# A change to a kernel

A Trainium2 kernel in Tile for eight cores. Each change is traced through the code before it is run; then its result is given, and at the end why.

## The inputs

From the reference program:

~~~python
D_MODEL = 1024
BATCH = 1
SEQ = 512
DEPTH = 1
CHUNK = 64
EPS = 1e-6
A_HEADS = 8
A_DK = 128
A_DV = 256
CONV_W = 4
B_HEADS = 4
B_DK = 256
B_DV = 512
ROPE_BASE = 10000.0
D_FF = 4 * D_MODEL
A_QK = A_HEADS * A_DK
A_V = A_HEADS * A_DV
B_QK = B_HEADS * B_DK
B_V = B_HEADS * B_DV
IN_SIZES = (A_QK, A_QK, A_V, A_V, A_HEADS, A_HEADS, B_QK, B_QK, B_V, B_V, D_MODEL, D_MODEL)
D_IN = sum(IN_SIZES)
kernel_name = "hybrid_gdn_retention_sandwich_block"
_drawn_inputs = setup_float32
def setup_float32(seed: int = 0) -> dict:
    key = jax.random.key(0)
    ks = jax.random.split(key, 16)
    L = DEPTH
    def nrm(k, shape, fan_in):
        return jax.random.normal(k, shape, jnp.float32) * fan_in ** -0.5
    def gain(k, shape):
        return 1.0 + 0.05 * jax.random.normal(k, shape, jnp.float32)
    x = jax.random.normal(ks[0], (BATCH, SEQ, D_MODEL), jnp.float32)
    dt = jnp.exp(jax.random.uniform(ks[8], (L, A_HEADS), jnp.float32,
                                    minval=math.log(1e-3), maxval=math.log(1e-1)))
    dt_bias = dt + jnp.log(-jnp.expm1(-dt))
    a_log = jnp.log(jax.random.uniform(ks[9], (L, A_HEADS), jnp.float32, minval=1.0, maxval=16.0))
    return {
        "x": x,
        "norm_mix_pre": gain(ks[1], (L, D_MODEL)),
        "norm_mix_post": gain(ks[2], (L, D_MODEL)),
        "norm_mlp_pre": gain(ks[3], (L, D_MODEL)),
        "norm_mlp_post": gain(ks[4], (L, D_MODEL)),
        "w_in": nrm(ks[5], (L, D_MODEL, D_IN), D_MODEL),
        "conv_a": nrm(ks[6], (L, CONV_W, 2 * A_QK + A_V), CONV_W),
        "a_log": a_log,
        "dt_bias": dt_bias,
        "norm_a": gain(ks[7], (L, A_DV)),
        "norm_b": gain(ks[10], (L, B_V)),
        "w_br_a": nrm(ks[11], (L, A_V, D_MODEL), A_V),
        "w_br_b": nrm(ks[12], (L, B_V, D_MODEL), B_V),
        "w_out": nrm(ks[13], (L, D_MODEL, D_MODEL), D_MODEL),
        "w_up": nrm(ks[14], (L, D_MODEL, D_FF), D_MODEL),
        "w_down": nrm(ks[15], (L, D_FF, D_MODEL), D_FF),
    }
def setup_float32(seed=0):
    import zlib
    import numpy as np
    out = dict(_drawn_inputs(seed))
    spreads = {}
    factors = {}
    for name, (base, spread) in spreads.items():
        noise = np.random.default_rng([zlib.crc32(name.encode()), seed]).standard_normal(out[name].shape)
        drawn = base * np.exp(spread * noise) if base else spread * noise
        out[name] = __import__('jax').numpy.asarray(drawn.astype(out[name].dtype))
    for name, factor in factors.items():
        out[name] = (out[name] * factor).astype(out[name].dtype)
    return out
def setup_inputs():
    return {k: jnp.asarray(v).astype(jnp.bfloat16) for k, v in setup_float32(0).items()}
~~~

## The kernel

This version passes the check below. Parts that the changes do not touch are left out, as marked.

~~~python
import math
import ml_dtypes
import numpy as np
import concourse.bass as bass
from concourse import mybir
BF = mybir.dt.bfloat16
F32 = mybir.dt.float32
ACT = mybir.ActivationFunctionType
ALU = mybir.AluOpType
GROUP = [list(range(8))]
P = 128
T = 512
D = 1024
KT = 8
EPS = 1e-6
O_QA, O_KA, O_VA, O_ZA, O_BD = 0, 1024, 2048, 4096, 6144
# ... lines 17 to 57 left out
def kernel(tc, ins, outs):
# ... lines 59 to 65 left out
    head = nc.snap(pid // 2)
    qk_off = nc.snap((pid % 2) * 1024 + head * 256 + O_QB)
    with (
        tc.sbuf_pool(name="const", bufs=1) as cp,
        tc.sbuf_pool(name="wts", bufs=1) as wp,
        tc.sbuf_pool(name="act", bufs=1) as ap,
        tc.sbuf_pool(name="tmp", bufs=2) as tp,
        tc.psum_pool(name="pj", bufs=3) as pj,
        tc.psum_pool(name="sm", bufs=5) as sm,
    ):
        def table(name):
            return tc.keep_in_program_order(nc.scalar.preload_act_table_set(name))
        xin = ap.tile([P, 4, D], BF, name="xin", tag="ysa")
        idt = cp.tile([P, P], BF, name="idt")
        vst = cp.tile([52, P], BF, name="vst")
        vrow = lambda nm: ins[nm][0, :].rearrange("(a b) -> a b", b=P)
        nc.scalar.preload_act_table_set("natural_log_exp_and_others")
        for t in range(4):
            nc.sync.dma_start(out=xin[:, t, :], in_=ins["x"][0, t * P : (t + 1) * P, :])
# ... lines 85 to 87 left out
        ident = idt[:]
        adt = cp.tile([P, 2, 8], BF, name="adt")
        core = cp.tile([P, 16 + T], F32, name="core")
        sel, pairm, mask = core[:, 0:8], core[:, 8:16], core[:, 16:]
        cv = ins["conv_a"][0]
        nc.gpsimd.dma_start(out=vst[32:40, :], in_=cv[:, bass.ds(pid * 128, 1152)].rearrange("t (a b) -> t a b", b=P)[:, 0:9:8, :])
        nc.gpsimd.dma_start(out=vst[40:48, :], in_=cv[:, bass.ds(pid * 256 + 2048, 256)].rearrange("t (a b) -> t a b", b=P))
        win = ins["w_in"][0].rearrange("(k p) c -> p k c", p=P)
        def load_w(name, off, n):
            t = wp.tile([P, KT, n], BF, name=name, tag=name)
            nc.sync.dma_start(out=t[:], in_=win[:, :, bass.ds(off, n)])
            return t
        w_bd = wp.tile([P, KT, 16], BF, name="w_bd")
        nc.sync.dma_start(out=w_bd[:], in_=win[:, :, O_BD : O_BD + 16])
        w_ka = load_w("w_ka", pid * 128 + O_KA, 128)
        nc.sync.dma_start(out=adt[:, 0, :], in_=ins["a_log"][0:1, :].broadcast_to([P, 8]))
        nc.sync.dma_start(out=adt[:, 1, :], in_=ins["dt_bias"][0:1, :].broadcast_to([P, 8]))
        nc.sync.dma_start(out=vst[48:50, :], in_=vrow("norm_a"))
        nc.sync.dma_start(out=vst[50:52, :], in_=ins["norm_b"][0, bass.ds(pid * 256, 256)].rearrange("(a b) -> a b", b=P))
        nc.sync.dma_start(out=core[:], in_=d_core[bass.ds(pid, 1), :, :].rearrange("o p s -> (o p) s"))
# ... lines 108 to 115 left out
        w_va = load_w("w_va", pid * 256 + O_VA, 256)
        w_qk = load_w("w_qk", qk_off, 256)
        rot = cp.tile([P, 2 * T + P + 64], BF, name="rot")
        nc.sync.dma_start(out=rot[:], in_=d_bf[:, 10 * P :])
        fold = [rot[:, 2 * T + P + 32 * b : 2 * T + P + 32 * b + 32] for b in range(2)]
        cos, sin = rot[:, 0:T], rot[:, T : 2 * T]
        w_za = load_w("w_za", pid * 256 + O_ZA, 256)
# ... lines 123 to 126 left out
        xown = cp.tile([64, D], BF, name="xown")
        for hf in range(2):
            nc.sync.dma_start(out=xown[hf * 32 : hf * 32 + 32, :], in_=ins["x"][0, bass.ds(pid * 32 + hf * 256, 32), :])
        wq = cp.tile([P, 256], BF, name="wq")
        for q in range(4):
            nc.sync.dma_start(out=wq[32 * q : 32 * q + 32, :], in_=ins["norm_mlp_post"][0:1, q * 256 : (q + 1) * 256].broadcast_to([32, 256]))
        def load_rows(name, src, tag):
            t = wp.tile([P, 2, D], BF, name=name, tag=tag)
            nc.sync.dma_start(out=t[:], in_=src.rearrange("(k p) c -> p k c", p=P))
            return t
        w_bra = []
        for h in range(2):
            t = wp.tile([P, 1, D], BF, name=f"w_bra{h}", tag=("w_ka", "w_qa")[h])
            nc.sync.dma_start(out=t[:, 0, :], in_=ins["w_br_a"][0, h * P : (h + 1) * P, :])
# ... lines 141 to 146 stand in the diff
            nc.sync.dma_start(out=t[:], in_=ins["w_up"][0, :, h * 256 : (h + 1) * 256].rearrange("(k p) c -> p k c", p=P))
            w_up.append(t)
        w_dn = [load_rows(f"w_dn{h}", ins["w_down"][0, h * 256 : (h + 1) * 256, :], ("w_qk", "w_vb")[h]) for h in range(2)]
        ones_bf = cp.tile([P, P], BF, name="ones_bf")
        nc.vector.memset(ones_bf[:], 1.0)
        ones_f = cp.tile([P, P], F32, name="ones_f")
# ... lines 153 to 155 left out
        id4 = ident.unsqueeze(1).broadcast_to([P, 4, P])
        fc = cp.tile([P, 4 * P], F32, name="fc")
        nc.gpsimd.tensor_copy(fc[:, 0 : 2 * P], bf[:, 0 : 2 * P])
        nc.gpsimd.tensor_copy(fc[:, 2 * P : 3 * P], ident)
        nc.gpsimd.tensor_copy(fc[:, 3 * P :], rot[:, 2 * T : 2 * T + P])
# ... lines 161 to 164 left out
        v_mix_pre, v_mix_post, v_mlp_pre, v_mlp_post = (vec[:, 8 * i : 8 * i + 8] for i in range(4))
# ... lines 166 to 168 left out
        def rstd(dst, src, n):
            nc.scalar.activation(dst, src, ACT.Ln, bias=EPS, scale=1.0 / n)
            nc.scalar.activation(dst, dst, ACT.Exp, scale=-0.5)
        xnT = ap.tile([P, KT, T], BF, name="xnT", tag="xn")
        xps = {}
        def evac_x(h):
            c = slice(h * 256, h * 256 + 256)
            for jj in (0, 3, 1, 2):
                src = xps[h, jj]
                if jj == 0 or jj == 1 or (h == 1 and jj == 2):
                    nc.vector.tensor_tensor(xnT[:, 2 * jj : 2 * jj + 2, c], src[:], v_mix_pre[:, 2 * jj : 2 * jj + 2].unsqueeze(2).broadcast_to([P, 2, 256]), ALU.mult)
                else:
                    for i in range(2):
                        j = 2 * jj + i
                        nc.scalar.activation(xnT[:, j, c], src[:, i, :], ACT.Copy, scale=v_mix_pre[:, j : j + 1])
# ... lines 184 to 186 left out
        junk = [tp.tile([P, D], BF, name="junk", tag="rn") for _ in range(2)]
# ... lines 188 to 190 left out
        def x_add(t):
            nc.vector.tensor_tensor(ss[:, t, 0:1], ss[:, t, 0:1], ss[:, t, 1:2], ALU.add)
            rstd(rs[:, t : t + 1], ss[:, t, 0:1], D)
        def x_tile(t):
            nc.vector.tensor_scalar(dgx[:, t, :], ident, rs[:, t : t + 1], None, ALU.mult)
# ... lines 196 to 198 left out
        with tc.manual_schedule(engines=MANUAL):
            warm = sm.tile([P, P], F32, name="warm", tag="sm")
            for _ in range(36):
                nc.tensor.matmul(warm[:], ones_bf[:], ones_bf[:], start=True, stop=True)
            v0ps = pj.tile([P, 8], BF, name="v0ps", tag="pj")
# ... lines 204 to 206 left out
            for h in range(2):
                for jj in range(4):
                    late = h == 1 and jj > 0
                    xps[h, jj] = (pj if late else sm).tile([P, 2, 256], F32, name=f"xps{h}{jj}", tag="pj" if late else "sm")
# ... lines 211 to 214 left out
            nc.tensor.transpose(v0ps[:], vst[0:8, :], ident[0:8, 0:8])
# ... lines 216 to 223 left out
        def g_proj_half(ws, hf, done):
            ps = pj.tile([P, 2, 256], F32, name="ps", tag="pj")
# ... lines 226 to 232 left out
        def g_proj(w, c0, done):
            ps = pj.tile([P, T], F32, name="ps", tag="pj")
            for k in range(KT):
                nc.tensor.matmul(ps[:], w[:, k, c0 : c0 + P], xnT[:, k, :], start=(k == 0), stop=(k == KT - 1))
                if k in (1, 3, 5):
                    yield
            done(ps)
            yield
        clock = [0, 0]
        queue = []
        def defer(n, fn):
            clock[1] += 1
            queue.append((clock[0] + n, clock[1], fn))
# ... lines 246 to 252 left out
        def pump(n):
            for _ in range(n):
                flush()
                next(fill, None)
                clock[0] += 1
        def conv_taps(taps, eng):
            dg = tp.tile([P, 4, P], BF, name="cdg")
            for j in range(4):
                eng.tensor_scalar(dg[:, j, :], ident, taps[:, j : j + 1], None, ALU.mult)
            return dg
        def evac_raw(ps):
            raw = tp.tile([P, T + 4], BF, name="rawb")
            nc.vector.memset(raw[:, 0:4], 0.0)
            nc.scalar.copy(raw[:, 4:], ps[:])
            return raw
        def g_conv(raw, dg):
            acc = pj.tile([P, T], F32, name="ps", tag="pj")
            for j in range(4):
                nc.tensor.matmul(acc[:], dg[:, j, :], raw[:, j + 1 : j + 1 + T], start=(j == 0), stop=(j == 3))
                if j == 1:
                    yield
            e = tp.tile([P, T], F32, name="sil_e")
            nc.scalar.activation(e[:], acc[:], ACT.Tanh, scale=0.5)
            return acc, e
        def pool_conv(ps, w):
            acc = tp.tile([P, T], F32, name="vacc")
            tap = ap.tile([P, 3, T], BF, name="vtap")
            for j in range(3):
                nc.scalar.activation(tap[:, j, :], ps[:], ACT.Copy, scale=w[:, j : j + 1])
            nc.scalar.activation(acc[:], ps[:], ACT.Copy, scale=w[:, 3:4])
            for j in range(3):
                nc.gpsimd.tensor_tensor(acc[:, 3 - j :], acc[:, 3 - j :], tap[:, j, : T - 3 + j], ALU.add)
            return acc
        def tanh_half(acc):
            e = tp.tile([P, T], F32, name="sil_e")
            nc.scalar.activation(e[:], acc[:], ACT.Tanh, scale=0.5)
            return e
        def silu2(dst, acc, e):
            nc.vector.scalar_tensor_tensor(dst, e[:], 1.0, acc[:], ALU.add, ALU.mult)
        def l2_sq(src2):
            sq = tp.tile([P, T], BF, name="sq")
            nc.scalar.activation(sq[:], src2, ACT.Square, scale=0.5)
            return sq
        def l2_sum(sq):
            ps = sm.tile([P, 4], F32, name="l2s", tag="sm")
# ... lines 298 to 300 left out
            nc.vector.tensor_scalar(r[:], ps[:], EPS, None, ALU.add)
# ... lines 302 to 304 left out
        def l2_diag(r2, scale):
            dg = tp.tile([P, 4, P], BF, name="l2d")
            for n in range(4):
                nc.vector.tensor_scalar(dg[:, n, :], ident, r2[:, n : n + 1], 0.5 * scale, ALU.mult, ALU.mult)
            return dg
        def l2_mul(dst, src2, dg):
            pb = sm.tile([P, T], F32, name="l2b", tag="sm")
            nc.tensor.matmul(pb[:], ones_bf[:], dg[:].rearrange("p a b -> p (a b)"), start=True, stop=True)
            nc.vector.tensor_tensor(dst, src2, pb[:], ALU.mult)
        kT = ap.tile([P, T], BF, name="kT")
        qT = ap.tile([P, T], BF, name="qT")
        kc = ap.tile([P, T], BF, name="kc", tag="kc")
        qc = ap.tile([P, T], BF, name="qc", tag="qc")
        vT = ap.tile([P, 2, T], BF, name="vT")
        qe = ap.tile([P, T], BF, name="qe")
        at = ap.tile([P, 4, P], BF, name="at")
        vbe = ap.tile([P, 4, 256], BF, name="vbe")
        vb = ap.tile([P, 4, 256], BF, name="vb")
        gsB = ap.tile([P, 2, 2, 256], BF, name="gsB")
        gsA = ap.tile([P, 2, T], BF, name="gsA")
        gate = ap.tile([P, 2, 8, 2, 32], BF, name="gate", tag="qbT")
        gate_r = ap.tile([P, 2, 8, 2, 32], BF, name="gate_r")
        og = ap.tile([P, 4, 2, P], F32, name="og")
# ... lines 328 to 335 stand in the diff
        eT = ap.tile([P, T], F32, name="eT", tag="eT")
        hbeta = ap.tile([P, 4], F32, name="hbeta")
        ha = ap.tile([P, 2, 2, 256], BF, name="ha")
        hb = ap.tile([P, 2, 2, 256], BF, name="hb")
        hnab = cp.tile([P, 4], F32, name="hnab")
        def collective(stream, dst, src, **kw):
            with tc.collective(replica_groups=GROUP, shared_outs=[dst], sems=1, stream=stream) as cc:
                (recv,) = cc.sems
                inc = cc.remote_dma_broadcast_einops(dst, src, remote_sem=recv, **kw)
                cc.wait_inc(recv, inc, acquire=[dst])
        def filler():
            box = {}
            def gate_silu(dst):
                def fin(ps):
                    e = tp.tile([P, T], F32, name="sil_e")
                    nc.scalar.activation(e[:], ps[:], ACT.Tanh, scale=0.5)
                    def post():
                        silu2(dst, ps, e)
                    defer(2, post)
                return fin
            def conv_v(h):
                def fin(ps):
                    acc = pool_conv(ps, c_v[h])
                    box[h] = acc
                return fin
            def silu_v(h):
                box[2 + h] = tanh_half(box[h])
                defer(1, lambda: silu2(vT[:, h, :], box[h], box[2 + h]))
            yield from g_proj(w_qa, 0, lambda ps: box.update(q=evac_raw(ps)))
            yield from g_proj(w_va, 0, conv_v(0))
            acc, e = yield from g_conv(box["q"], taps["q"])
            defer(2, lambda: silu2(qc[:], acc, e))
            defer(3, lambda: box.update(sq=l2_sq(qc[:])))
            defer(5, lambda: box.update(r2=l2_sum(box["sq"])))
# ... lines 370 to 378 stand in the diff
            qk = ap.tile([P, 2, T], BF, name="qk")
            def rotary(i):
                m0, m1, op = ((cos, sin, ALU.subtract), (sin, cos, ALU.add))[i]
                a = tp.tile([P, T], BF, name="ra")
                b = tp.tile([P, T], BF, name="rb")
# ... lines 384 to 399 stand in the diff
                    nc.tensor.transpose(vtps[:, n, h * P : (h + 1) * P], vT[:, h, n * P : (n + 1) * P], ident)
            for u in range(2):
                for n in range(2 * u, 2 * u + 2):
# ... lines 403 to 409 stand in the diff
                nc.tensor.matmul(aps[:, n, :], kT[:, n * P : (n + 1) * P], qT[:, n * P : (n + 1) * P], start=True, stop=True)
            nc.vector.tensor_tensor(at[:], aps[:], dT[:], ALU.mult)
            defer(1, lambda: (nc.vector.tensor_tensor(qe[:], qT[:], eT[:], ALU.mult), done.add("at")))
            yield
            def vals(hf):
                for t in (2 * hf, 2 * hf + 1):
                    ps = pj.tile([P, 256], F32, name="psv", tag="pj")
                    for k in range(KT):
                        nc.tensor.matmul(ps[:], xnT[:, k, t * P : (t + 1) * P], w_vb[:, k, :], start=(k == 0), stop=(k == KT - 1))
                        if k == 3:
                            yield
                    nc.scalar.copy(vb[:, t, :], ps[:])
                    yield
            pT = {}
            def scores(hf):
                q1 = hf * 256 + 256
                for u in range(hf + 1):
                    ps = pj.tile([P, 2, 256], F32, name="ps", tag="pj")
                    for t in (2 * u, 2 * u + 1):
                        q0 = max(hf * 256, t * P)
                        for k in range(2):
                            nc.tensor.matmul(ps[:, t - 2 * u, 0 : q1 - q0], kq[:, 1, k, t * P : (t + 1) * P], kq[:, 0, k, q0:q1], start=(k == 0), stop=(k == 1))
                        pt = ap.tile([P, 256], BF, name=f"pT{hf}{t}")
                        nc.vector.tensor_tensor(pt[:, 0 : q1 - q0], ps[:, t - 2 * u, 0 : q1 - q0], mask[:, q0 - t * P : q1 - t * P], ALU.mult)
                        pT[hf, t] = pt
                    yield
            def attend(hf):
                q1 = hf * 256 + 256
                ps = pj.tile([P, 2, 256], F32, name="ps", tag="pj")
                for h in range(2):
                    for t in range(2 * hf + 2):
                        q0 = max(hf * 256, t * P)
                        nc.tensor.matmul(ps[:, h, q0 - hf * 256 :], vb[:, t, h * P : (h + 1) * P], pT[hf, t][:, 0 : q1 - q0], start=(t == 0), stop=(t == 2 * hf + 1), skip_group_check=True)
                sq = tp.tile([P, 2, 256], BF, name="sq")
                nc.scalar.activation(sq[:], ps[:], ACT.Square)
                for h in range(2):
                    nc.vector.scalar_tensor_tensor(hb[:, hf, h, :], ps[:, h, :], hnab[:, 2 + h : 3 + h], gsB[:, hf, h, :], ALU.mult, ALU.mult)
                yield
                ssb = sm.tile([P, 2], F32, name="ssb", tag="sm")
                for n in range(2):
                    for h in range(2):
                        nc.tensor.matmul(ssb[:, n : n + 1], sq[:, h, n * P : (n + 1) * P], ones_bf[:, 0:1], start=(h == 0), stop=(h == 1))
                ssb_s = ap.tile([P, 2], F32, name=f"ssb_s{hf}")
                nc.vector.tensor_copy(ssb_s[:], ssb[:])
                ssb_r = ap.tile([P, 8, 2], F32, name=f"ssb_r{hf}")
                collective(f"s{hf}", ssb_r[:], ssb_s[:], repeat="R p f -> S p R f")
                def rb_sum():
                    m = ap.tile([P, 2, 8], F32, name="ssb_m")
                    nc.vector.tensor_tensor(m[:], ssb_r[:].rearrange("p r n -> p n r"), pairm.unsqueeze(1).broadcast_to([P, 2, 8]), ALU.mult)
                    sb = ap.tile([P, 2], F32, name="ssb_p")
                    nc.vector.tensor_reduce(sb[:], m[:], mybir.AxisListType.X, ALU.add)
                    box["rb", hf] = pow_rstd(sb[:], 512.0, 2)
                def rb_mul():
# ... lines 463 to 471 stand in the diff
                    if hf == 1:
                        table("natural_log_exp_and_others")
                    defer(2, lambda: nc.vector.tensor_scalar(
                        gate[:, hf].rearrange("p s g t -> p g s t"), e[:].rearrange("p (g s t) -> p g s t", g=2, s=8), 0.5, 0.5, ALU.mult, ALU.add))
                    defer(2, lambda: collective(f"g{hf}", gate_r[:, hf].rearrange("p r g t -> p r (g t)"), gate[:, hf].rearrange("p s g t -> p s (g t)"), rearrange="R p S f -> S p R f"))
                return g_proj_half([(w_ga, 0), (w_gg, 0)], hf, fin)
# ... lines 478 to 484 stand in the diff
            yield from gate_b(0)
# ... lines 486 to 504 stand in the diff
                yield
        def pow_rstd(src, n, width):
            v = tp.tile([P, 4], F32, name="pw")
            nc.vector.tensor_scalar(v[:, 0:width], src, 1.0 / n, EPS, ALU.mult, ALU.add)
            w = tp.tile([P, 4], F32, name="pw2")
            nc.gpsimd.tensor_tensor(w[:, 0:width], v[:, 0:width], mhalf[:, 0:width], ALU.pow)
            return w
        def row_diag(w, width):
            dg = tp.tile([P, 4, P], BF, name="l2d")
            for n in range(width):
                nc.vector.tensor_scalar(dg[:, n, :], ident, w[:, n : n + 1], None, ALU.mult)
            return dg
        def row_bcast(dg, width):
# ... lines 518 to 524 stand in the diff
                    for k in range(2):
                        nc.tensor.matmul(ps[:, jj, :], w[k][:, (j + jj) * P : (j + jj + 1) * P], src[k], start=(k == 0), stop=(k == 1))
                o = ys[:, hf, :, j : j + 2, :].rearrange("p s j t -> p j s t")
                i = ps[:].rearrange("p j (s t) -> p j s t", s=8)
                if j % 4 == 0:
                    nc.vector.tensor_copy(o, i)
# ... lines 531 to 537 stand in the diff
            kps = pj.tile([P, T], F32, name="ps", tag="pj")
            for k in range(KT):
                nc.tensor.matmul(kps[:], w_ka[:, k, :], xnT[:, k, :], start=(k == 0), stop=(k == KT - 1))
            nc.vector.tensor_copy(vec[:, 8:52], v1ps[:, 8:52])
            taps["k"] = conv_taps(c_k, nc.vector)
            hs = ap.tile([P, 4], F32, name="hs")
            tmp8 = ap.tile([P, 2, 8], F32, name="tmp8")
            nc.vector.tensor_tensor(tmp8[:], adt[:], sel.unsqueeze(1).broadcast_to([P, 2, 8]), ALU.mult)
            nc.vector.tensor_reduce(hs[:, 0:2], tmp8[:], mybir.AxisListType.X, ALU.add)
# ... lines 547 to 550 left out
            bps_ = pj.tile([P, 4, 16], F32, name="bps_", tag="pj")
# ... lines 552 to 557 left out
            nc.vector.tensor_tensor(
                bdm[:], bd[:].rearrange("p t (a h) -> p t a h", a=2),
                sel.unsqueeze(1).unsqueeze(1).broadcast_to([P, 4, 2, 8]), ALU.mult)
            nc.vector.tensor_reduce(bsel[:], bdm[:], mybir.AxisListType.X, ALU.add)
            zz = ap.tile([P, 4], F32, name="zz")
            nc.vector.tensor_scalar(zz[:], bsel[:, :, 1], hs[:, 1:2], None, ALU.add)
# ... lines 564 to 567 left out
            nc.scalar.activation(th[:], bsel[:, :, 0], ACT.Exp, scale=-1.0)
            nc.scalar.activation(za_[:], za_[:], ACT.Exp, scale=-1.0)
# ... lines 570 to 572 left out
            next(c1)
            beta = ap.tile([P, 4], F32, name="beta")
            nc.vector.tensor_scalar(th[:], th[:], 1.0, None, ALU.add)
            nc.vector.reciprocal(beta[:], th[:])
            nc.vector.tensor_scalar(hbeta[:], beta[:], 0.5, None, ALU.mult)
            dB = ap.tile([P, 4, P], BF, name="dB")
            for n in range(4):
                nc.gpsimd.tensor_scalar(dB[:, n, :], ident, beta[:, n : n + 1], None, ALU.mult)
            try:
                next(c1)
# ... lines 583 to 585 left out
            nc.vector.scalar_tensor_tensor(g[:], zz[:], 0.0, za_[:], ALU.max, ALU.add)
# ... lines 587 to 593 left out
            gps = sm.tile([P, 12], F32, name="gps", tag="sm")
# ... lines 595 to 599 left out
            dps = sm.tile([P, 4, P], F32, name="dps", tag="sm")
# ... lines 601 to 607 left out
            nc.vector.tensor_tensor(dT[:], dT[:], incl_bf.unsqueeze(1).broadcast_to([P, 4, P]), ALU.mult)
            bps = sm.tile([P, 4, P], F32, name="bps", tag="sm")
            nc.tensor.matmul(bps[:], ones_bf[:], dB[:], start=True, stop=True)
            eps_ = sm.tile([P, 4, P], F32, name="eps_", tag="sm")
            for n in range(4):
                nc.tensor.matmul(eps_[:, n, :], g[:, n : n + 1].broadcast_to([P, P]), incl_f, start=True, stop=True)
# ... lines 614 to 646 left out
            yps = sm.tile([P, 4, P], F32, name="yps", tag="sm")
            for n in range(4):
                nc.tensor.matmul(yps[:, n, :], Ns[0][:, n, :], ident, start=True, stop=True)
            nc.vector.scalar_tensor_tensor(XT[:], Ns[0][:], -1.0, id4, ALU.mult, ALU.add)
            nc.vector.scalar_tensor_tensor(X[:], yps[:], -1.0, id4, ALU.mult, ALU.add)
            yield 2
            for i in range(1, 7):
                yps = sm.tile([P, 4, P], F32, name="yps", tag="sm")
                mm4(yps, Ns[i], X)
                W = tp.tile([P, 4, P], BF, name="W")
                nc.vector.scalar_tensor_tensor(W[:], yps[:], -1.0, id4, ALU.mult, ALU.add)
                yield 2
                if i < 6:
                    xps_ = sm.tile([P, 4, P], F32, name="xps_", tag="sm")
                    mm4(xps_, XT, W)
                    X = tp.tile([P, 4, P], BF, name="X")
                    nc.scalar.copy(X[:], xps_[:])
                xtps = sm.tile([P, 4, P], F32, name="xtps", tag="sm")
                mm4(xtps, W, XT)
                XT = tp.tile([P, 4, P], BF, name="XT")
                nc.scalar.copy(XT[:], xtps[:])
# ... lines 668 to 670 left out
            wps = sm.tile([P, 4, P], F32, name="wps", tag="sm")
# ... lines 672 to 675 left out
            yield "vbe"
            S = None
            for n in range(4):
                c = slice(n * P, (n + 1) * P)
                vn_ps = sm.tile([P, 256], F32, name="vn_ps", tag="sm")
                nc.tensor.matmul(vn_ps[:], XT[:, n, :], vbe[:, n, :], start=True, stop=(S is None))
                if S is not None:
                    nc.tensor.matmul(vn_ps[:], wT[:, n, :], S[:], start=False, stop=True)
# ... lines 684 to 687 left out
                if n < 3:
                    s_ps = sm.tile([P, 256], F32, name="s_ps", tag="sm")
                    nc.tensor.matmul(s_ps[:], kd[:, n, :], vn[:], start=True, stop=True)
                    Sn = tp.tile([P, 256], BF, name="S")
                    if S is None:
                        nc.vector.tensor_copy(Sn[:], s_ps[:])
                    else:
                        nc.vector.scalar_tensor_tensor(Sn[:], S[:], ge[:, 8 + n : 9 + n], s_ps[:], ALU.mult, ALU.add)
                o_ps = sm.tile([P, 2, P], F32, name="o_ps", tag="sm")
                for h in range(2):
                    nc.tensor.matmul(o_ps[:, h, :], vn[:, h * P : (h + 1) * P], at[:, n, :], start=True, stop=(S is None))
                    if S is not None:
                        nc.tensor.matmul(o_ps[:, h, :], S[:, h * P : (h + 1) * P], qe[:, c], start=False, stop=True)
                for h in range(2):
                    nc.vector.scalar_tensor_tensor(og[:, n, h, :], o_ps[:, h, :], hnab[:, h : h + 1], gsA[:, h, c], ALU.mult, ALU.mult)
                nc.scalar.activation(sqa[:, n], o_ps[:], ACT.Square)
                S = Sn
                yield 2
                if n % 2 == 1:
                    hf = n // 2
                    ssa = sm.tile([P, 2], F32, name="ssa", tag="sm")
# ... lines 709 to 711 left out
                    box[hf] = pow_rstd(ssa[:], 256.0, 2)
                    if hf == 0:
                        defer(3, lambda: a_out(0))
            yield 3
            a_out(1)
        def a_out(hf):
            dg = row_diag(box[hf], 2)
            defer(1, lambda: a_out2(hf, dg))
        def a_out2(hf, dg):
            n = 2 * hf
            pb = row_bcast(dg, 2)
# ... lines 723 to 729 stand in the diff
                else:
# ... lines 731 to 740 stand in the diff
        with tc.manual_schedule(engines=MANUAL):
            for n in chain():
                if isinstance(n, str):
                    while n not in done:
# ... lines 745 to 753 stand in the diff
        ln2 = ap.tile([P, 2], F32, name="ln2")
        s22 = ap.tile([P, 2], F32, name="s22")
        def bc(w):
            return w.unsqueeze(2).broadcast_to([P, KT, 32])
# ... lines 758 to 764 stand in the diff
                m = tp.tile([P, KT, 32], F32, name=f"mg{g_}", tag=f"r{g_}")
                nc.vector.tensor_tensor(m[:], ps[:], gate_r[:, hf, :, g_, :], ALU.mult)
                mg.append(m)
                if g_ == 0:
                    yield
            mm = tp.tile([P, KT, 32], BF, name="mm", tag="X")
            nc.vector.tensor_tensor(mm[:], mg[0][:], mg[1][:], ALU.add)
            yield
            mps = sm.tile([P, KT, 32], F32, name="mps", tag="sm")
            for j in range(KT):
                if j == 4:
                    yield
                for k in range(KT):
                    nc.tensor.matmul(mps[:, j, :], w_out[:, k, j * P : (j + 1) * P], mm[:, k, :], start=(k == 0), stop=(k == KT - 1))
            sq = tp.tile([P, KT, 32], BF, name="nsq", tag="XT")
            nc.scalar.activation(sq[:], mps[:], ACT.Square)
            t1 = tp.tile([P, KT, 32], F32, name="nt1", tag="ra")
            nc.vector.tensor_tensor(t1[:], mps[:], bc(v_mix_post), ALU.mult)
            t2 = tp.tile([P, KT, 32], F32, name="nt2", tag="rb")
            nc.vector.tensor_tensor(t2[:], t1[:], bc(v_mlp_pre), ALU.mult)
            yield
            nps = sm.tile([P, 32], F32, name="nps", tag="sm")
# ... lines 787 to 789 left out
            rstd(rr[:], nps[:], D)
            rb = rr[:].unsqueeze(1).broadcast_to([P, KT, 32])
            t3 = tp.tile([P, KT, 32], F32, name="nt3", tag="l2d")
            nc.vector.tensor_tensor(t3[:], t2[:], rb, ALU.mult)
            hx = tp.tile([P, KT, 32], BF, name="hx", tag="W")
            nc.vector.tensor_tensor(hx[:], t3[:], xw[:, :, ts], ALU.add)
            collective(f"h{hf}", hr[hf][:].rearrange("p r j t -> p r (j t)"), hx[:].rearrange("p j t -> p (j t)"), repeat="R p f -> S p R f")
            yield
            nc.vector.tensor_tensor(t1[:], t1[:], rb, ALU.mult)
            nc.vector.tensor_tensor(x1[:, :, ts], t1[:], xo[:, :, ts], ALU.add)
            yield
        def token_major(hf):
            ts = slice(hf * 32, hf * 32 + 32)
            ps = sm.tile([P, 256], F32, name="xtp", tag="sm")
# ... lines 804 to 806 left out
            nc.vector.tensor_copy(x1t[:, hf, :], ps[:])
# ... lines 808 to 811 left out
            tot = sm.tile([P, 1], F32, name="tot", tag="sm")
            nc.tensor.matmul(tot[:], blk_f, s1[:], start=True, stop=True)
            nc.scalar.activation(ln2[:, hf : hf + 1], tot[:], ACT.Ln, bias=EPS, scale=1.0 / D)
            nc.scalar.activation(s22[:, hf : hf + 1], ln2[:, hf : hf + 1], ACT.Exp, scale=-2.0)
            nc.vector.tensor_scalar(s22[:, hf : hf + 1], s22[:, hf : hf + 1], 1.0 / D, None, ALU.mult)
            nc.vector.tensor_scalar(ln2[:, hf : hf + 1], ln2[:, hf : hf + 1], -1.0, None, ALU.mult)
            yield
        ysf = ap.tile([P, 2, 2, D], BF, name="ysf", tag="ysa")
        yrf = ap.tile([P, 2, 2, D], BF, name="yrf", tag="yrb")
        def mlp(hf):
            ff = []
            for f in range(0, 4, 2):
                ps = pj.tile([P, 2, 256], F32, name="ps", tag="pj")
                for i in range(2):
                    for k in range(KT):
                        nc.tensor.matmul(
                            ps[:, i, :].rearrange("p (r t) -> p r t", r=8), w_up[f // 2][:, k, i * P : (i + 1) * P],
                            hr[hf][:, :, k, :], start=(k == 0), stop=(k == KT - 1))
# ... lines 830 to 852 stand in the diff
            for b in range(2):
                for q in range(4):
                    nc.tensor.matmul(ps[32 * q : 32 * q + 32, :], fold[b], yrf[:, hf, b, q * 256 : q * 256 + 256], start=(b == 0), stop=(b == 1))
# ... lines 856 to 871 stand in the diff
                    nc.sync.dma_start(
                        out=out[0, hf * 256 : hf * 256 + 256, q * 256 : q * 256 + 256].rearrange("(r t) f -> t r f", t=32),
                        in_=or_[32 * q : 32 * q + 32, hf])
            yield
        def keep_warm(n):
            ps = sm.tile([P, T], F32, name="warm2", tag="sm")
            for _ in range(n):
                nc.tensor.matmul(ps[:], ident, w_brb[0][:, 0:T], start=True, stop=True)
            return iter([0])
        with tc.manual_schedule(engines=MANUAL):
            m, p = [mid(0), mid(1)], [mlp(0), mlp(1)]
            tk, fn = [token_major(0), token_major(1)], [final(0), final(1)]
            pumped = (m[0], 3, m[0], 4, m[0], m[0], 3, m[0])
            for g_ in pumped:
                if isinstance(g_, int):
# ... lines 887 to 895 stand in the diff
~~~

## The check

Each version is built for the chip and then run in the instruction-level simulator with its race detector on. The run must end, and the outputs must be finite and agree with the reference within bounds. A version can fail by a data race, a semaphore race, a deadlock, NaN or inf, wrong values, a read of memory that it has not written, or a refusal by the build. The simulator fills memory that was never written with NaN and refuses most reads of bytes that still belong to an earlier tile. Tile gives a tile its slot at its first write; tiles of one tag take their slots in the order in which the code first writes them, while other ready work may be reordered; a deadlock over slots is found when the kernel is built.

## Change 1, to the kernel above

~~~diff
--- before.py
+++ after.py
@@ -141,6 +141,9 @@
             w_bra.append(t[:, 0, :])
         w_brb = load_rows("w_brb", ins["w_br_b"][0], "w_va")
         w_brb = [w_brb[:, k, :] for k in range(2)]
+        w_out = wp.tile([P, KT, D], BF, name="w_out")
+        for h in range(2):
+            nc.sync.dma_start(out=w_out[:, 4 * h : 4 * h + 4, :], in_=ins["w_out"][0, 512 * h : 512 * h + 512, :].rearrange("(k p) c -> p k c", p=P))
         w_up = []
         for h in range(2):
             t = wp.tile([P, KT, 256], BF, name=f"w_up{h}", tag=("w_gb", "w_za")[h])
@@ -328,8 +331,6 @@
         sqa = ap.tile([P, 4, 2, P], BF, name="sqa")
         ysa = None
         ysb = ap.tile([P, 2, 8, KT, 32], BF, name="ysb", tag="ysb")
-        yra = ap.tile([P, 2, 8, KT, 32], BF, name="yra", tag="yra")
-        yrb = ap.tile([P, 2, 8, KT, 32], BF, name="yrb", tag="yrb")
         xo = ap.tile([P, KT, 64], F32, name="xo")
         xw = ap.tile([P, KT, 64], F32, name="xw")
         dT = ap.tile([P, 4, P], F32, name="dT", tag="dT")
@@ -370,9 +371,7 @@
             defer(8, lambda: box.update(dg=l2_diag(box["r2"], 128.0**-0.5)))
             defer(10, lambda: (l2_mul(qT[:], qc[:], box["dg"]), done.add("qT")))
             yield
-            yield from g_proj(w_va, P, conv_v(1))
             defer(2, lambda: silu_v(0))
-            defer(9, lambda: silu_v(1))
             rr = [tp.tile([P, T], BF, name=f"r{i}") for i in range(2)]
             for i in range(2):
                 yield from g_proj(w_qk, i * P, lambda ps, i=i: nc.scalar.copy(rr[i][:], ps[:]))
@@ -384,16 +383,15 @@
                 nc.vector.tensor_tensor(a[:], rr[0][:], m0, ALU.mult)
                 nc.vector.tensor_tensor(b[:], rr[1][:], m1, ALU.mult)
                 nc.vector.tensor_tensor(qk[:, i, :], a[:], b[:], op)
-            def gather():
-                collective("qk", qk_r[:].rearrange("p r k t -> p r (k t)"), qk[:].rearrange("p k t -> p (k t)"), repeat="R p f -> S p R f")
-                nc.sync.dma_start(out=kq[:], in_=qk_r[:, bass.ds(head * 2, 2), :, :])
-                w_out.append(wp.tile([P, KT, D], BF, name="w_out", tag="w_out"))
-                for h in range(2):
-                    nc.sync.dma_start(out=w_out[0][:, 4 * h : 4 * h + 4, :], in_=ins["w_out"][0, 512 * h : 512 * h + 512, :].rearrange("(k p) c -> p k c", p=P))
-            defer(1, lambda: rotary(0))
-            defer(3, lambda: rotary(1))
-            defer(4, gather)
+            def gather(i):
+                collective(f"qk{i}", qk_r[i][:], qk[:, i, :], repeat="R p f -> S p R f")
+                nc.sync.dma_start(out=kq[:, :, i, :], in_=qk_r[i][:, bass.ds(head * 2, 2), :])
+            defer(1, lambda: (rotary(0), gather(0)))
+            defer(3, lambda: (rotary(1), gather(1)))
+            yield from g_proj(w_va, P, conv_v(1))
+            defer(9, lambda: silu_v(1))
             yield from g_proj(w_za, 0, gate_silu(gsA[:, 0, :]))
+            yield from g_proj(w_za, P, gate_silu(gsA[:, 1, :]))
             vtps = sm.tile([P, 4, 256], BF, name="vtps", tag="sm")
             for n in range(4):
                 for h in range(2):
@@ -403,7 +401,6 @@
                     nc.scalar.activation(vbe[:, n, :], vtps[:, n, :], ACT.Copy, scale=hbeta[:, n : n + 1])
                 yield
             done.add("vbe")
-            yield from g_proj(w_za, P, gate_silu(gsA[:, 1, :]))
             assert "qT" in done and "kT" in done
             aps = sm.tile([P, 4, P], F32, name="aps", tag="sm")
             for n in range(4):
@@ -463,9 +460,9 @@
                     pb = row_bcast(box["rbd", hf], 2)
                     nc.vector.tensor_tensor(hb[:, hf], hb[:, hf], pb[:, 0:256].unsqueeze(1).broadcast_to([P, 2, 256]), ALU.mult)
                     done.add(f"hb{hf}")
-                defer(5, rb_sum)
-                defer(8, lambda: box.update({("rbd", hf): row_diag(box["rb", hf], 2)}))
-                defer(9, rb_mul)
+                defer(4, rb_sum)
+                defer(7, lambda: box.update({("rbd", hf): row_diag(box["rb", hf], 2)}))
+                defer(8, rb_mul)
             def gates(hf):
                 def fin(ps):
                     e = tanh_half(ps)
@@ -478,7 +475,7 @@
             def branch_b(hf):
                 while f"hb{hf}" not in done:
                     yield
-                yield from g_branch_out(w_brb, [hb[:, hf, k, :] for k in range(2)], "b", hf, ysb, yrb)
+                yield from g_branch_out(w_brb, [hb[:, hf, k, :] for k in range(2)], "b", hf, ysb)
                 done.add(f"b{hf}")
             def gate_b(hf):
                 return g_proj_half([(w_gb, 0), (w_gb, P)], hf, gate_silu(gsB[:, hf].rearrange("p h t -> p (h t)")))
@@ -486,19 +483,22 @@
             yield from vals(0)
             yield from scores(0)
             yield from attend(0)
-            yield from gates(0)
-            xo_ps = sm.tile([P, KT, 64], F32, name="xo_ps", tag="sm")
-            for j in range(KT):
-                nc.tensor.matmul(xo_ps[:, j, :], xown[:, j * P : (j + 1) * P], ident[0:64, 0:64], start=True, stop=True)
-            nc.vector.tensor_copy(xo[:], xo_ps[:])
-            nc.gpsimd.tensor_tensor(xw[:], xo[:], v_mlp_pre.unsqueeze(2).broadcast_to([P, KT, 64]), ALU.mult)
-            yield
-            yield from gate_b(1)
-            yield from scores(1)
+            def residual():
+                xo_ps = sm.tile([P, KT, 64], F32, name="xo_ps", tag="sm")
+                for j in range(KT):
+                    nc.tensor.matmul(xo_ps[:, j, :], xown[:, j * P : (j + 1) * P], ident[0:64, 0:64], start=True, stop=True)
+                nc.vector.tensor_copy(xo[:], xo_ps[:])
+                nc.gpsimd.tensor_tensor(xw[:], xo[:], v_mlp_pre.unsqueeze(2).broadcast_to([P, KT, 64]), ALU.mult)
+                yield
+            def rest():
+                for gen in (gates(0), gate_b(1), gates(1), residual(), scores(1), vals(1), attend(1)):
+                    yield from gen
+            others = rest()
+            while "hb0" not in done:
+                next(others)
+                yield
             yield from branch_b(0)
-            yield from vals(1)
-            yield from attend(1)
-            yield from gates(1)
+            yield from others
             yield from branch_b(1)
             done.add("end")
             while True:
@@ -518,7 +518,7 @@
             pb = sm.tile([P, T], F32, name="l2b", tag="sm")
             nc.tensor.matmul(pb[:, 0 : width * P], ones_bf[:], dg[:, 0:width, :], start=True, stop=True)
             return pb
-        def g_branch_out(w, src, nm, hf, ys, yr):
+        def g_branch_out(w, src, nm, hf, ys):
             for j in range(0, KT, 2):
                 ps = pj.tile([P, 2, 256], F32, name="ps", tag="pj")
                 for jj in range(2):
@@ -531,7 +531,9 @@
                 else:
                     nc.scalar.copy(o, i)
                 yield
-            collective(f"{nm}{hf}", yr[:, hf].rearrange("p r j t -> p r (j t)"), ys[:, hf].rearrange("p s j t -> p s (j t)"), rearrange="R p S f -> S p R f")
+            if nm not in land:
+                land[nm] = ap.tile([P, 2, 8, KT, 32], BF, name=f"yr{nm}", tag=f"yr{nm}")
+            collective(f"{nm}{hf}", land[nm][:, hf].rearrange("p r j t -> p r (j t)"), ys[:, hf].rearrange("p s j t -> p s (j t)"), rearrange="R p S f -> S p R f")
         def chain():
             v1ps = sm.tile([P, 52], BF, name="v1ps", tag="sm")
             nc.tensor.transpose(v1ps[:], vst[:], ident[0:52, 0:52])
@@ -723,7 +725,7 @@
             nc.vector.tensor_tensor(
                 ha[:, hf].rearrange("p h (m t) -> p m h t", m=2), og[:, n : n + 2],
                 pb[:, 0:256].rearrange("p (m t) -> p m t", m=2).unsqueeze(2).broadcast_to([P, 2, 2, P]), ALU.mult)
-            gen = g_branch_out(w_bra, [ha[:, hf, k, :] for k in range(2)], "a", hf, ysa, yra)
+            gen = g_branch_out(w_bra, [ha[:, hf, k, :] for k in range(2)], "a", hf, ysa)
             def step():
                 if next(gen, 0) != 0:
                     defer(1, step)
@@ -731,10 +733,10 @@
                     done.add(f"a{hf}")
             defer(2, step)
         ysa = ap.tile([P, 2, 8, KT, 32], BF, name="ysa", tag="ysa")
-        qk_r = wp.tile([P, 8, 2, T], BF, name="qk_r", tag="w_out")
+        qk_r = [ap.tile([P, 8, T], BF, name=f"qk_r{i}", tag=("yra", "yrb")[i]) for i in range(2)]
         kq = ap.tile([P, 2, 2, T], BF, name="kq")
-        w_out = []
         box = {}
+        land = {}
         done = set()
         taps = {}
         fill = filler()
@@ -745,9 +747,8 @@
                         pump(1)
                 else:
                     pump(n)
-            while not {"a0", "a1", "b0"} <= done:
+            while not {"a0", "b0"} <= done:
                 pump(1)
-            w_out = w_out[0]
         x1 = ap.tile([P, KT, 64], F32, name="x1", tag="dTb")
         x1t = ap.tile([P, 2, 256], F32, name="x1t", tag="eT")
         hr = [ap.tile([P, 8, KT, 32], BF, name=f"hr{i}", tag=("og", "kq")[i]) for i in range(2)]
@@ -758,7 +759,7 @@
         def mid(hf):
             ts = slice(hf * 32, hf * 32 + 32)
             mg = []
-            for g_, yr in ((0, yra), (1, yrb)):
+            for g_, yr in ((0, land["a"]), (1, land["b"])):
                 ps = pj.tile([P, KT, 32], F32, name="ps", tag="pj")
                 for r in range(8):
                     nc.tensor.matmul(ps[:], ident, yr[:, hf, r, :, :], start=(r == 0), stop=(r == 7))
@@ -830,23 +831,24 @@
                     if (f, i) != (2, 1):
                         yield
                 rl = tp.tile([P, 2, 256], F32, name="rl", tag="sil_e")
-                nc.vector.tensor_scalar(rl[:], ps[:], 0.0, None, ALU.max)
                 for i in range(2):
+                    nc.vector.tensor_scalar(rl[:, i, :], ps[:, i, :], 0.0, None, ALU.max)
                     t = ap.tile([P, 2, P], BF, name=f"ff{hf}{f + i}", tag=f"N{f + i}" if hf == 0 else f"N{(f + i + 4) if f + i < 3 else str()}")
                     nc.scalar.activation(
                         t[:].rearrange("p b (s t) -> p s b t", s=8), rl[:, i, :].rearrange("p (s b t) -> p s b t", s=8, b=2), ACT.Square)
                     ff.append(t)
             yield
             for b in range(2):
+                pss = [pj.tile([P, 512], F32, name="ps", tag="pj") for _ in range(2)]
+                for f, ch in ((0, 0), (1, 0), (0, 1), (1, 1), (2, 0), (3, 0), (2, 1), (3, 1)):
+                    nc.tensor.matmul(pss[ch][:], ff[f][:, b, :], w_dn[f // 2][:, f % 2, ch * 512 : ch * 512 + 512], start=(f == 0), stop=(f == 3))
+                    if f == 1 and ch == 1:
+                        yield
                 for ch in range(2):
-                    ps = pj.tile([P, 512], F32, name="ps", tag="pj")
-                    for f in range(4):
-                        nc.tensor.matmul(ps[:], ff[f][:, b, :], w_dn[f // 2][:, f % 2, ch * 512 : ch * 512 + 512], start=(f == 0), stop=(f == 3))
                     o = ysf[:, hf, b, ch * 512 : ch * 512 + 512]
-                    (nc.vector.tensor_copy if ch == 0 else nc.scalar.copy)(o, ps[:])
-                    if ch == 1:
-                        collective(f"f{hf}{b}", yrf[:, hf, b], ysf[:, hf, b], rearrange="R (S t) f -> S (R t) f")
-                    yield
+                    (nc.vector.tensor_copy if ch == 0 else nc.scalar.copy)(o, pss[ch][:])
+                collective(f"f{hf}{b}", yrf[:, hf, b], ysf[:, hf, b], rearrange="R (S t) f -> S (R t) f")
+                yield
         or_ = ap.tile([P, 2, 8, 256], BF, name="or_", tag="xn")
         def final(hf):
             ps = sm.tile([P, 256], F32, name="fps", tag="sm")
@@ -856,16 +858,16 @@
             s1 = tp.tile([P, 1], F32, name="s1")
             junk = tp.tile([P, 256], BF, name="junk2", tag="vn")
             nc.scalar.activation(junk[:], ps[:], ACT.Square, accum_out=s1[:])
+            t1 = tp.tile([P, 256], F32, name="ft1", tag="cdg")
+            nc.vector.tensor_tensor(t1[:], ps[:], wq[:], ALU.mult)
             yield
             tot = sm.tile([P, 1], F32, name="tot", tag="sm")
             nc.tensor.matmul(tot[:], blk_f, s1[:], start=True, stop=True)
             sr = tp.tile([P, 1], F32, name="sr")
             nc.scalar.activation(sr[:], tot[:], ACT.Ln, bias=EPS, scale=s22[:, hf : hf + 1])
             nc.scalar.activation(sr[:], sr[:], ACT.Exp, bias=ln2[:, hf : hf + 1], scale=-0.5)
-            t1 = tp.tile([P, 256], F32, name="ft1", tag="cdg")
-            nc.vector.scalar_tensor_tensor(t1[:], ps[:], sr[:], wq[:], ALU.mult, ALU.mult)
             os_ = tp.tile([P, 256], BF, name="os_", tag="S")
-            nc.vector.tensor_tensor(os_[:], t1[:], x1t[:, hf, :], ALU.add)
+            nc.vector.scalar_tensor_tensor(os_[:], t1[:], sr[:], x1t[:, hf, :], ALU.mult, ALU.add)
             for u in range(2):
                 collective(f"o{hf}{u}", or_[64 * u : 64 * u + 64, hf], os_[64 * u : 64 * u + 64, :], repeat="R p f -> S p R f")
                 for q in range(2 * u, 2 * u + 2):
@@ -887,9 +889,9 @@
                     pump(g_)
                 else:
                     next(g_)
-            while "end" not in done:
+            while not {"a1", "end"} <= done:
                 pump(1)
             flush()
             for g_ in (m[0], m[1], p[0], p[0], m[1], p[0], p[0], m[1], m[1], p[0], m[1], p[0], tk[0], p[0], tk[0], p[0], m[1], 2,
-                       p[1], p[1], p[1], tk[1], p[1], tk[1], p[1], fn[0], p[1], fn[0], p[1], p[1], fn[1], fn[1]):
+                       p[1], tk[1], p[1], tk[1], p[1], fn[0], p[1], fn[0], p[1], p[1], p[1], p[1], fn[1], fn[1]):
                 next(keep_warm(g_) if isinstance(g_, int) else g_)
~~~

### Trace

1. Hunks in order.
- `w_out`: becomes a tile of its own in `wp`, loaded early on sync.
- `yra`/`yrb`: their early allocation goes; the tags now serve `qk_r[0]`, `qk_r[1]`, then `land["a"]`, `land["b"]`, then `yrf` on `yrb`.
- Filler: `g_proj(w_va, P, conv_v(1))` and `defer(9, lambda: silu_v(1))` move behind the `w_qk` projections; the qk gather splits in two; `w_za` half 1 moves in front of `vtps`.
- `attend`: defers become 4, 7, 8.
- Filler tail: `residual` and `rest`, with `others` stepped until `hb0`.
- `g_branch_out`: loses `yr` and allocates `land[nm]`.
- Main wait: `{"a0","b0"}` before `mid`, `{"a1","end"}` after the pumped part.
- `mlp`: relu per half; two PSUM tiles `pss` open at once.
- `final`: `wq` multiply first, then one `scalar_tensor_tensor`.
- Step list: reordered.

2. Do the moved receive buffers fit? `qk_r[i]` is 8*512*2 = 8192 B per partition; `[P, 2, 8, KT, 32]` in BF is 2*8*8*32*2 = 8192 B. `w_out` is 8*1024*2 = 16384 B, as its tag was. Nothing grows.

3. Does the split gather keep its layout? Before, `kq[:, r, k, :]` came from `qk_r[:, head*2+r, k, :]`. Now `kq[:, :, i, :]` is `[P,2,T]`, read from `qk_r[i][:, bass.ds(head * 2, 2), :]`, also `[P,2,T]`. `scores` reads `kq[:, 1, k, ...]` with the same meaning. `gather(0)` runs behind `rotary(0)` in one lambda, so `qk[:, 0]` is written first.

4. Tag order on `yrb`: `qk_r[1]` (written by `gather(1)`), `land["b"]` (written by collective b0, after `hb0`, which needs scores and thus `kq`), `yrf` (written by f00). f00 is the sixth `p[0]` step, list index 11; `mid(1)` reads `land["b"]` in its second step, index 4. The order holds.

5. `pow_rstd` at 4, `row_diag` at 7, `rb_mul` at 8 keep producer before consumer.

6. Timing of the moved v projection. `g_proj` yields at k = 1, 3, 5 and once after `done(ps)`, so four pumps a call. `pump` flushes, steps the filler once, then adds one to `clock[0]`. Let the last segment of `g_proj(w_va, P, conv_v(1))`, where `box[1]` is set, run at clock v.
- Clock v+1: the filler resumes, `defer(9, lambda: silu_v(1))` queues for v+10, and `w_za` half 0 runs its first segment in the same step.
- v+1 to v+4: half 0. v+5 to v+8: half 1.
- v+9: the filler resumes after half 1 and reaches `vtps`.

7. Who writes `vT[:, 1, :]`, and when? The only printed writer is in `silu_v`: `defer(1, lambda: silu2(vT[:, h, :], box[h], box[2 + h]))`. `silu_v(1)` runs at v+10, so that `silu2` runs at v+11. The reader is `nc.tensor.transpose(vtps[:, n, h * P : (h + 1) * P], vT[:, h, n * P : (n + 1) * P], ident)` for h = 0, 1 and n = 0..3, all eight without a yield, at v+9. The transposes with h = 1 are therefore issued two clocks ahead of the write.

8. Does the old order confirm this count? There the defer was also queued at v+1, with the write at v+11; two `w_qk` calls ran v+1 to v+8, `w_za` half 0 v+9 to v+12, and `vtps` came at v+13. That had two clocks of slack. The change replaces twelve pumps between projection and transposes with eight, while the 9 stays.

9. Could something else hold the transposes back? The lines between contain no test on `done` for v; `done.add("vbe")` follows the reads, and the later assert names only `qT` and `kT`. The body of `flush` is left out; `defer` queues `clock[0] + n`, and it would have to fire two clocks early to save the read. Tile orders a read behind writes already issued, not ones that the program issues later; the later write is merely held behind the read.

10. What lies in those bytes? `vT` has its own name in `ap`, with one buffer and no shared tag shown. `silu_v(0)` was queued for two clocks after the `yield` before `w_qk`, so half 0 and the tile's slot exist. Half 1 has had no write, on any core or schedule. The transposes read never-written SBUF, which holds NaN. The value would pass on by `vbe[:, n, :]` with scale `hbeta`, into `vn_ps` and the outputs.

11. Remaining places. `mid(0)` now starts before a1 is done, and `hr[0]` shares tag `og`. `a_out2(1)`, the last reader of `og`, is due one clock after the chain ends; 3 + 4 + 3 pumps precede the fifth `m[0]` step that writes `hr[0]`, so the read is issued first. `xw` comes from `residual`, behind three half projections whose yield count is left out; 8 steps before `hb0`, one with b0 and ten pumped give 19, enough for four yields each, otherwise open. `ysf` on tag `ysa` waits for `a1`.

12. `mlp`: each `pss` tile is its own bank, with start at f = 0 and stop at f = 3 per chunk; the PSUM page clears bits per bank, so the interleaved groups do not disturb each other. Three `pj` slots carry two open tiles. Steps total 3 + 1 + 4 = 8, and the list has eight `p[0]` and eight `p[1]`.

13. `final`: `(ps*wq)*sr + x1t` equals the old expression; the first operation has a single PSUM input, the second reads SBUF only, and `ft1` fits `cdg` at 1024 B.

14. Weighing: the forecast is a failure at the `vtps` transposes, which read `vT[:, 1, :]` two pumps before its first write, certain on every schedule because program order itself is wrong. The possible late `residual` would be met afterwards. NaN downstream is the consequence; the fault first met is the read of unwritten memory.

Verdict before the run: it reads memory that it has not written, or goes out of bounds (chance of passing: 5 in 100).

### Result

The version produced NaN or inf.

~~~text
concourse.bass_interp.WorkerFailure: Worker process crashed during simulation: 1 (exit code 1), 2 (exit code 1), 3 (exit code 1), 4 (exit code 1), 5 (exit code 1), 6 (exit code 1), 7 (exit code 1), 8 (exit code 1)
Worker 1 raised bass_rust.NonfiniteError: vtps_856 has 16384 nan elements, 50%
(The other workers' errors are in this exception's `raised`, and on stderr.)
~~~

## Trying a fix

Steps 6 to 8 found it: at v+9 the transposes read `vT[:, 1, :]`, whose `silu2` comes at v+11. Each `vbe` activation reads `vtps[:, n, :]`, 128 by 256 elements; the h = 1 half is 16384, the message's 50%. Shortening the 9 keeps the new projection order.

~~~diff
--- before.py
+++ after.py
@@ -390,5 +390,5 @@
             defer(3, lambda: (rotary(1), gather(1)))
             yield from g_proj(w_va, P, conv_v(1))
-            defer(9, lambda: silu_v(1))
+            defer(6, lambda: silu_v(1))
             yield from g_proj(w_za, 0, gate_silu(gsA[:, 0, :]))
             yield from g_proj(w_za, P, gate_silu(gsA[:, 1, :]))
~~~

`silu_v(1)` now runs at v+7 and its `silu2` at v+8, one pump before the transposes at v+9. The first `w_za` gate has used its `sil_e` tile by v+6 and the second writes one at v+8, so two slots suffice. No space is added. The remaining risk is a fault that the crash hid, in the reused `yra` and `yrb` tags, in the late `residual`, or in `mid(0)` starting before a1. Chance of passing: 85 in 100.

The patched version passed the check.

The pass confirms that `vT[:, 1, :]` is now written before the transposes; the patched version was not run on a chip. The patch cures the fault: `silu2` moves from v+11 to v+8. It leaves one pump of slack where the kernel had two, and gives up three pumps between the projection and `silu_v(1)`. These clocks assume that `flush`, whose body is left out, runs each entry at the clock it was queued for; both runs fit that. No part of the change is undone. The `vtps` block still tests no flag for `vT`, a place for a guard.

## Why change 1 failed

Program order decides the case: Tile can order a read only behind writes already traced, and it adds no wait for a write that a deferred function issues later. In the original kernel the deferral had a longer run of filler in front of its reader: two `w_qk` calls and one `w_za` call, twelve pumps. Only that count protected the lines.

On a chip this does harm: half of `vtps` would carry whatever bytes lay in `vT`, through `vbe` into the outputs (not run).

The trace in hindsight. The forecast was right about the failure and its place, but not about its kind: step 14 and the verdict named a read of unwritten memory as the fault first met, while the check reported NaN. The cause is the same: the simulator fills never-written bytes with NaN, and it reported that NaN in `vtps`, which the transposes had filled from `vT`. Step 7 decided it, with the clocks of step 6 and the old order in step 8; all three hold.

Step 9 rested on the left-out body of `flush`; the NaN in `vtps` settles that the deferral did not run early enough. Step 10 said the value "would pass on" to the outputs; this run stopped earlier, at `vtps`, and reported NaN there, not a refused read of `vT`.

Step 11 left the timing of `residual` open, since the yields of `g_proj_half` are left out. The patched version leaves `residual` where the change put it, so its pass settles that. Steps 2 to 5, 12 and 13 recount correctly.

To carry over. When generator steps are moved into or out of the stretch between a deferred write and its reader, or the `defer` itself is moved, recount the pumps between the defer and the read, including a defer nested inside the deferred function.
